# A change to a kernel

A Trainium2 kernel in raw Bass. Each change is traced through the code before it is run; then its result is given, and at the end why.

## The inputs

From the reference program:

~~~python
D_MODEL = 1024
BATCH = 1
SEQ = 512
DEPTH = 1
CONV_CH = D_MODEL
CONV_WIDTH = 31
HEAD_DIM = 64
N_Q_HEADS = D_MODEL // HEAD_DIM
N_KV_HEADS = N_Q_HEADS // 8
GROUP = N_Q_HEADS // N_KV_HEADS
WINDOW = 128
ROT_DIM = HEAD_DIM // 4
ROPE_THETA = 500000.0
W_CONV_COLS = 2 * CONV_CH
W_Q_COLS = N_Q_HEADS * HEAD_DIM
W_KV_COLS = N_KV_HEADS * HEAD_DIM
W_GATE_COLS = 2 * D_MODEL
IN_COLS = W_CONV_COLS + W_Q_COLS + 2 * W_KV_COLS + W_GATE_COLS
N_EXPERTS = 32
TOP_K = 4
D_EXPERT = D_MODEL
SWIGLU_LIMIT = 7.0
SWIGLU_ALPHA = 1.702
EXPERT_BLOCK = 128
RMS_EPS = 1e-5
LN_EPS = 1e-5
kernel_name = "hybrid_conformer_swa_sink_moe_block"
F32 = jnp.float32
_drawn_inputs = setup_inputs
def setup_inputs(seed: int = 0) -> dict:
    key = jax.random.key(seed)
    ks = jax.random.split(key, 20)
    L, D, C, E, F = DEPTH, D_MODEL, CONV_CH, N_EXPERTS, D_EXPERT
    nrm = lambda k, shape, fan: jax.random.normal(k, shape, F32) * (fan ** -0.5)
    x = jax.random.normal(ks[0], (BATCH, SEQ, D), F32)
    positions = jnp.broadcast_to(jnp.arange(SEQ, dtype=jnp.int32), (BATCH, SEQ))
    return {
        "x": x,
        "positions": positions,
        "g_mix_norm": 1.0 + 0.02 * jax.random.normal(ks[1], (L, D), F32),
        "w_in": nrm(ks[2], (L, D, IN_COLS), D),
        "w_dw": nrm(ks[3], (L, CONV_WIDTH, C), CONV_WIDTH),
        "b_dw": 0.01 * jax.random.normal(ks[4], (L, C), F32),
        "g_conv_ln": 1.0 + 0.02 * jax.random.normal(ks[5], (L, C), F32),
        "b_conv_ln": 0.01 * jax.random.normal(ks[6], (L, C), F32),
        "w_conv_out": nrm(ks[7], (L, C, D), C),
        "attn_sinks": 0.5 * jax.random.normal(ks[8], (L, N_Q_HEADS), F32),
        "w_attn_out": nrm(ks[9], (L, N_Q_HEADS * HEAD_DIM, D), N_Q_HEADS * HEAD_DIM),
        "w_out": nrm(ks[10], (L, D, D), D),
        "g_ffn_norm": 1.0 + 0.02 * jax.random.normal(ks[11], (L, D), F32),
        "w_router": nrm(ks[12], (L, D, E), D),
        "b_router": 0.01 * jax.random.normal(ks[13], (L, E), F32),
        "w_mlp1": nrm(ks[14], (L, E, D, 2 * F), D),
        "b_mlp1": 0.01 * jax.random.normal(ks[15], (L, E, 2 * F), F32),
        "w_mlp2": nrm(ks[16], (L, E, F, D), F),
        "b_mlp2": 0.01 * jax.random.normal(ks[17], (L, E, D), F32),
        "g_final": 1.0 + 0.02 * jax.random.normal(ks[18], (D,), F32),
    }
def setup_inputs(seed=0):
    import zlib
    import numpy as np
    out = dict(_drawn_inputs(seed))
    spreads = {}
    factors = {'b_conv_ln': 2.803, 'attn_sinks': 5.901, 'b_mlp1': 8.0, 'b_mlp2': 8.0, 'g_final': 2.906}
    for name, (base, spread) in spreads.items():
        noise = np.random.default_rng([zlib.crc32(name.encode()), seed]).standard_normal(out[name].shape)
        drawn = base * np.exp(spread * noise) if base else spread * noise
        out[name] = __import__('jax').numpy.asarray(drawn.astype(out[name].dtype))
    for name, factor in factors.items():
        out[name] = (out[name] * factor).astype(out[name].dtype)
    return out
~~~

## The kernel

This version passes the check below. Parts that the changes do not touch are left out, as marked.

~~~python
from contextlib import ExitStack
import numpy as np
import concourse.bass as bass
from concourse import mybir
F32 = mybir.dt.float32
F32R = mybir.dt.float32r
BF16 = mybir.dt.bfloat16
I32 = mybir.dt.int32
ALU = mybir.AluOpType
ACT = mybir.ActivationFunctionType
AX = mybir.AxisListType
P = 128
D = 1024
SEQ = 512
TT = SEQ // P
KB = D // P
TAPS = 31
TAPS_V = 25
TAPS_P = TAPS - TAPS_V
HALO = TAPS - 1
CW = SEQ + HALO
HEADS = 16
KV = 2
HD = 64
WIN = 128
SCALE = HD ** -0.5
EPS = 1e-5
E = 32
TOPK = 4
CAP = 96
G = 32
NG = CAP // G
K_EACH = 4
PAIRS = KB // 2
FC = 256
LIMIT = 7.0
ALPHA = 1.702
MORE = (SEQ * TOPK) // CAP
NSLOT = 4
LIST = 3
I_MEAN, I_VAR = 7, 11
NU = 16
C_CONV, C_Q, C_KV, C_GATE, C_COUT, C_AOUT, C_WOUT, N_CHUNK = 0, 16, 24, 28, 44, 52, 60, 68
SKIP = (26, 27)
C_LATE = C_COUT - 2
def used(n):
    return n + 1 if isinstance(n, int) and n < SKIP[0] else n + 1 - len(SKIP)
def loads(n):
    return n // NSLOT + 1 - (n > SKIP[0] and n % NSLOT >= SKIP[0] % NSLOT)
def upper(t, n):
    return (t.hi_early if n < C_LATE else t.hi_late)[(used(n) - 1) % 2]
def gate_bank(n):
    return {C_COUT - 3: 6, C_COUT - 2: 7, C_COUT - 1: 6}.get(n, n % NSLOT)
K_ID, K_MEAN, K_ONE, K_ROT, K_MASK = 0, 128, 256, 384, 512
K_FREQ = K_MASK + 512
K_HALFPI = K_FREQ + 1
K_P = K_HALFPI + 1
K_E = K_P + 1
K_TILE = K_E + E
K_SEG = K_TILE + TT
K_W = K_SEG + P
B_TRI, B_ONE, B_SLOT = 0, 128, 256
HOT = NG * P + CAP
PLACE = (0, 2 * G, G)
B_TOK = B_SLOT + HOT
B_W = B_TOK + TT * 3
V_DW, V_BDW, V_GLN, V_BLN, V_GMIX, V_BR = 0, 248, 256, 264, 272, 280
V_W = 281
TWO_PI = 2.0 * np.pi
PI_A = 6.28125
PI_B = float(np.floor((TWO_PI - PI_A) * 2**20) / 2**20)
PI_C = float(TWO_PI - PI_A - PI_B)
ROUND = 1.5 * 2.0**23
MASKED = -1e30
TAP_AT = {first + x: (block, x) for block, first in enumerate((4, 8, 12, 15, 19, 23, 26, 31)) for x in range(3)}
TAP_AT.update({28 + x: (6, x) for x in range(3)})
del TAP_AT[26], TAP_AT[27]
SUM_AT = {18: (1, 2), 22: (3,), 30: (4, 5), 34: (6,), 35: (7,)}
UNROUTED = 4096.0
NOWHERE = 1024.0
ROWS = SEQ * TOPK
SKIPPED = 4096.0
# ... lines 83 to 85 left out
    def __init__(self, eng, sem):
        self.eng, self.sem, self.n = eng, sem, 0
    def add(self, ins):
        ins.then_inc(self.sem, 1)
        self.n += 1
    def sync(self, back=0, base=0):
        self.eng.wait_ge(self.sem, base + self.n - back)
    def link(self, ins, base=0):
        self.add(ins)
        self.sync(0, base)
def at(ap3, i):
    return ap3[:, bass.ds(i, 1), :].rearrange("p a n -> p (a n)")
def flat(x):
    return x[:, :, :].rearrange("p a n -> p (a n)")
def halves(ap, n):
    return ap.rearrange("p (a n) -> p a n", n=n)
def rotated(t, j):
    return t.kT[:, j, WIN:] if j < KV else t.qT[:, j - KV, :]
def bias_part(x):
    return x % TT, x // TT, (0, 1, 2, 3, 6, 7, 0, 1)[x]
def gated_bias(pe, t, x):
    j, c, b = bias_part(x)
    pe.matmul(t.bank[b][:, :], t.gT[:, j, :], t.b2[:, c * SEQ:(c + 1) * SEQ], start=True, stop=True).then_inc(t.s_bias, 1)
def heads_of(ap, u):
    hp, blk = (u // 8) * 4 + (u % 2) * 2, (u // 2) % 4
    return ap[:, hp:hp + 2, blk * WIN:(blk + 1) * WIN]
def dense_half(nc, t):
# ... lines 113 to 115 left out
    with nc.Block() as block:
        @block.sync
        def _(sp):
            for q in range(4):
                sp.dma_start(t.xT[:, 2 * q:2 * q + 2, :], t.d_xT[:, 2 * q:2 * q + 2, :]).then_inc(t.s_xT[q], 16)
            for s in range(NSLOT):
                sp.dma_start(t.wring[:, s, :], t.d_dense[s]).then_inc(t.s_w[s], 16)
                if s == 1:
                    sp.dma_start(t.kf[:, :], t.d_kf).then_inc(t.s_kf, 16)
            with sp.Fori(1, C_KV // NSLOT) as r:
                for s in range(NSLOT):
                    sp.wait_ge(t.s_prod, (r - 1) * NSLOT + s + 1)
                    sp.dma_start(t.wring[:, s, :], t.d_dense[bass.ds(r * NSLOT + s, 1)].rearrange("a p n -> (a p) n")).then_inc(t.s_w[s], 16)
            for n in range(C_KV, C_GATE + NSLOT):
                if n not in SKIP:
# ... lines 131 to 133 left out
            with sp.Fori(C_GATE // NSLOT + 1, N_CHUNK // NSLOT) as r:
                for s in range(NSLOT):
                    sp.wait_ge(t.s_prod, (r - 1) * NSLOT + s - 1)
                    sp.dma_start(t.wring[:, s, :], t.d_dense[bass.ds(r * NSLOT + s, 1)].rearrange("a p n -> (a p) n")).then_inc(t.s_w[s], 16)
            sp.wait_ge(t.s_prod, used(C_WOUT - 1))
            sp.dma_start(t.h[:, :, :], t.d_x.rearrange("(a p) d -> p a d", p=P)).then_inc(t.s_x, 16)
            sp.wait_ge(t.s_merge, 2 * KB)
            for q in range(PAIRS - 1):
                sp.dma_start(t.w1[:, 2 * q:2 * q + 2, :], t.d_w1[0, q]).then_inc(t.s_w1[q], 16)
            for q in range(2):
                sp.dma_start(t.w2[:, 2 * q:2 * q + 2, :, :], t.d_w2[0, q]).then_inc(t.s_w2[q], 16)
            sp.wait_ge(t.s_prod, used(N_CHUNK - 1))
            sp.dma_start(t.w1[:, KB - 2:KB, :], t.d_w1[0, PAIRS - 1]).then_inc(t.s_w1[PAIRS - 1], 16)
            for j in range(TT):
                sp.wait_ge(t.s_u2, j + 1)
# ... lines 149 to 151 left out
        def _(pool):
# ... lines 153 to 155 left out
            def weight_rest(slot, hi, count):
                pool.wait_ge(t.s_whi, count)
                pool.tensor_tensor(t.wlo[:, slot, :], t.wring[:, slot, :], hi.bitcast(F32), ALU.subtract).then_inc(t.s_wlo, 1)
            def rest(x, hi, lo, k, count):
                pool.wait_ge(t.s_hi, count)
                pool.tensor_tensor(lo[:, k, :], x[:, k, :], hi[:, k, :].bitcast(F32), ALU.subtract).then_inc(t.s_lo, 1)
            def add_rows(which, rows, k):
                if k > 1:
                    pool.wait_ge(t.s_csum, which * (KB - 1) + k - 1)
                total = t.csum[:, which, :]
                pool.tensor_tensor(total, rows[:, 0, :] if k == 1 else total, rows[:, k, :], ALU.add).then_inc(t.s_csum, 1)
            def add_conv(k):
                pool.wait_ge(t.s_conv, k + 1)
                add_rows(0, t.cv, k)
            for n in range(2):
                weight_rest(n, upper(t, n), n + 1)
            def third_sum(i, part):
                for x in range(max(1, 2 * part), 2 * part + 2):
                    pool.wait_ge(t.s_tapped, i * TAPS_P + x + 1)
                    pool.wait_ge(t.s_third, i * (TAPS_P - 1) + x - 1)
                    pool.tensor_tensor(t.odd[:, :], t.odd[:, :], t.xcos[:, x % 2, :], ALU.add).then_inc(t.s_third, 1)
            for n in range(2, C_COUT):
# ... lines 178 to 183 left out
                for k in {I_MEAN + 2: range(1, 4), I_MEAN + 3: range(4, KB)}.get(n - C_GATE, ()):
                    pool.wait_ge(t.s_lnsq, k + 1)
                    add_rows(1, t.xT, k)
                i = n - C_GATE - I_MEAN - 1
                for j in range(2 * i, 2 * i + 2) if 0 <= i < 5 else ():
# ... lines 189 to 207 left out
        def _(act):
            act.dma_start(t.chan[:, :], t.d_chan).then_inc(t.s_chan, 16)
            def weight_upper(slot, hi, loaded):
                act.wait_ge(t.s_w[slot], loaded)
                act.activation(hi, t.wring[:, slot, :], ACT.Copy).then_inc(t.s_whi, 1)
            act.wait_ge(t.s_eps, 1)
            act.activation(t.nv1[:, 0:1], t.eps[:, 0:1], ACT.Sqrt).then_inc(t.s_root, 1)
            for k in range(0, KB, 2):
                act.wait_ge(t.s_xT[k // 2], 16)
                act.activation(t.uT[:, k, :], t.xT[:, k, :], ACT.Square).then_inc(t.s_sq, 1)
            weight_upper(0, upper(t, 0), 16)
            act.wait_ge(t.s_stat, 1)
# ... lines 220 to 230 left out
            def rotary_tables():
                act.wait_ge(t.s_ang, 2)
                act.activation(t.sin[:, :], t.ang[:, :], ACT.Sin).then_inc(t.s_rope, 1)
                act.activation(t.cos[:, :], t.cos[:, :], ACT.Sin, bias=t.kf[:, K_HALFPI:K_HALFPI + 1], scale=-1.0).then_inc(t.s_rope, 1)
            def taps(i, part):
                for x in range(2 * part, 2 * part + 2):
                    k = TAPS_V + x
                    if x == 0:
                        act.wait_ge(t.s_tap, i * (TAPS_V + 2) + 1)
                    if i == 0 and x == 1:
                        act.wait_ge(t.s_rope, 2)
                    if x and (i or x > 2):
                        act.wait_ge(t.s_third, i * (TAPS_P - 1) + max(x - 2, 0))
                    act.activation(t.xcos[:, x % 2, :] if x else t.odd[:, :], t.cT[:, i, k:k + SEQ], ACT.Copy,
                                   scale=t.chan[:, V_DW + i * TAPS + k:V_DW + i * TAPS + k + 1]).then_inc(t.s_tapped, 1)
# ... lines 246 to 272 left out
            def exponentials(u):
                act.wait_ge(t.s_max, u + 1)
                for x in range(4):
                    act.activation(t.sm[:, u % 2, x, :], t.sm[:, u % 2, x, :], ACT.Exp, bias=t.negm[:, u, x:x + 1],
                                   scale=SCALE, accum_out=t.rsum[:, u, x:x + 1]).then_inc(t.s_exp, 1)
                act.activation(t.esink[:, u, :], t.esink[:, u, :], ACT.Exp).then_inc(t.s_exp, 1)
            def upper_rows(ks):
                for k in ks:
                    act.wait_ge(t.s_ln, k + 1)
                    act.activation(t.cv_hi[:, k, :], t.cv[:, k, :], ACT.Copy).then_inc(t.s_hi, 1)
            for n in range(C_GATE, C_COUT):
# ... lines 284 to 304 left out
                for k in range(4 * (i - I_MEAN), 4 * (i - I_MEAN) + 4) if i in (I_MEAN, I_MEAN + 1) else ():
                    act.wait_ge(t.s_cent, k + 1)
                    act.activation(t.xT[:, k, :], t.cv[:, k, :], ACT.Square).then_inc(t.s_lnsq, 1)
                for k in range(4 * (i - I_VAR), 4 * (i - I_VAR) + 4) if i in (I_VAR, I_VAR + 1) else ():
                    act.wait_ge(t.s_lnt, k + 1)
                    act.activation(t.xT[:, k, :], t.cv[:, k, :], ACT.Sigmoid, bias=t.chan[:, V_BLN + k:V_BLN + k + 1],
                                   scale=t.chan[:, V_GLN + k:V_GLN + k + 1]).then_inc(t.s_lns, 1)
                    act.wait_ge(t.s_lns, k + 1)
# ... lines 313 to 361 left out
        def _(pe):
            def parts(out, lhs_hi, lhs_lo, rhs_hi, rhs_lo, start, stop):
                for i, (a, b) in enumerate(((lhs_hi, rhs_hi), (lhs_lo, rhs_hi), (lhs_hi, rhs_lo))):
                    mm = pe.matmul(out, a, b, start=start and i == 0, stop=stop and i == 2)
                return mm
            def upper_terms(s, ks):
                for k in ks:
                    if s == 0:
                        pe.wait_ge(t.s_hi, k + 1)
                    pe.matmul(bank[s][:, :], upper(t, s)[:, k * P:(k + 1) * P], t.u_hi[:, k, :], start=(k == 0), stop=False)
                    pe.matmul(bank[s][:, :], t.wlo[:, s, k * P:(k + 1) * P], t.u_hi[:, k, :], start=False, stop=False)
            def lower_terms(s):
                for k in range(KB):
                    if s == 0:
                        pe.wait_ge(t.s_lo, k + 1)
                    mm = pe.matmul(bank[s][:, :], upper(t, s)[:, k * P:(k + 1) * P], t.u_lo[:, k, :], start=False, stop=(k == KB - 1))
                mm.then_inc(t.s_prod, 1)
            def product(out, s, hi, count, rhs_hi, rhs_lo, ks=range(KB)):
                pe.wait_ge(t.s_wlo, count)
                for k in ks:
                    mm = parts(out, hi[:, k * P:(k + 1) * P], t.wlo[:, s, k * P:(k + 1) * P], rhs_hi[:, k, :], rhs_lo[:, k, :], k == 0, k == KB - 1)
                if KB - 1 in ks:
                    mm.then_inc(t.s_prod, 1)
            def scores(u):
# ... lines 386 to 392 left out
                for x in range(2):
                    for half in range(2):
                        rows = slice(half * HD, half * HD + HD)
                        mm = pe.matmul(bank[2 * (u % 2) + half][:, x * 2 * WIN:(x + 1) * 2 * WIN], t.qT[rows, hp + x, blk * WIN:(blk + 1) * WIN],
                                       t.kT[rows, kv, blk * WIN:(blk + 2) * WIN], start=True, stop=True)
                mm.then_inc(t.s_score, 1)
            pe.wait_ge(t.s_mean, 1)
# ... lines 400 to 410 left out
            for s in range(2, NSLOT):
                product(bank[s][:, :], s, upper(t, s), s + 1, t.u_hi, t.u_lo)
            with pe.Fori(1, C_KV // NSLOT) as r:
                for s in range(NSLOT):
                    pe.wait_ge(t.s_evac, r * 4 + s - 3)
# ... lines 416 to 420 left out
            for n in range(C_GATE, C_COUT):
                s, i = n % NSLOT, n - C_GATE
                if i == I_MEAN:
                    pe.wait_ge(t.s_csum, KB - 1)
                    pe.matmul(bank[6][:, :], t.kf[:, K_MEAN:K_MEAN + P], t.csum[:, 0, :], start=True, stop=True).then_inc(t.s_stat, 1)
                if i == I_VAR:
                    pe.wait_ge(t.s_csum, 2 * (KB - 1))
                    pe.matmul(bank[7][:, :], t.kf[:, K_MEAN:K_MEAN + P], t.csum[:, 1, :], start=True, stop=True).then_inc(t.s_stat, 1)
                pe.wait_ge(t.s_evac, used(n - NSLOT if n - NSLOT not in SKIP else n - 2 * NSLOT))
                if n == C_COUT - 3:
# ... lines 431 to 443 left out
                if i >= I_MEAN:
                    for j in range(2 * (i - I_MEAN), min(2 * (i - I_MEAN) + 2, KB + KV)):
                        if j >= 2:
                            pe.wait_ge(t.s_rot, j - 1)
                        else:
                            pe.wait_ge(t.s_v, 1)
                        pe.matmul(bank[4 + j % 2][:, :], t.kf[:, K_ROT:K_ROT + P], rotated(t, j), start=True, stop=True).then_inc(t.s_swap, 1)
            def turn_probs(u):
                pe.wait_ge(t.s_prob, u + 1)
                for kt in (1, 0):
                    if u:
                        pe.wait_ge((t.s_ept0, t.s_ept1)[kt], u)
                    for x in range(4):
                        mm = pe.transpose(bank[4 + kt][:, x * P:(x + 1) * P], t.sm[:, u % 2, x, kt * P:(kt + 1) * P], ident)
                    mm.then_inc(t.s_pt, 1)
# ... lines 459 to 471 left out
            def half_product(x):
                n = C_COUT + x // 2
                if x < 2:
                    pe.wait_ge(t.s_lo, KB + 4 * x + 4)
                elif x % 2 == 0:
                    pe.wait_ge(t.s_merge, x // 2)
                product(bank[7][:, :], n % NSLOT, upper(t, n), used(n), t.cv_hi, t.cv_lo, ks=range(x % 2 * 4, x % 2 * 4 + 4))
# ... lines 479 to 527 left out
            selb = t.selb[:, :, :]
            pe.matmul(halves(bank[6][:, 0:TT * E], E), t.kb[:, B_TRI:B_TRI + P], selb, start=True, stop=False)
            for j in range(TT - 1):
                for i in range(j + 1, TT):
                    mm = pe.matmul(bank[6][:, i * E:(i + 1) * E], t.kb[:, B_ONE:B_ONE + P], t.selb[:, j, :], start=False, stop=(j == TT - 2))
            mm.then_inc(t.s_route, 1)
            for j in range(TT):
# ... lines 535 to 543 left out
            for c in range(LIST):
                mm = pe.matmul(bank[7][0:1, c * P:(c + 1) * P], t.listcol[:, c:c + 1], ident, start=True, stop=True)
            mm.then_inc(t.s_listrow, 1)
            pe.wait_ge(t.s_diag, 1)
            pe.matmul(bank[4][:, 0:P], t.kf[:, K_ONE:K_ONE + P], t.diag[:, :], start=True, stop=True).then_inc(t.s_first, 1)
        @block.vector
        def _(dve):
# ... lines 551 to 553 left out
            for q in range(KB // 2):
                k = 2 * q + 1
                dve.wait_ge(t.s_xT[q], 16)
                dve.tensor_tensor(t.uT[:, k, :], t.xT[:, k, :], t.xT[:, k, :], ALU.mult).then_inc(t.s_sqodd, 1)
                dve.wait_ge(t.s_sqodd, q + 1)
                dve.wait_ge(t.s_sq, q + 1)
# ... lines 560 to 563 left out
            for k in range(KB):
                dve.scalar_tensor_tensor(t.uT[:, k, :], t.xT[:, k, :], t.chan[:, V_GMIX + k:V_GMIX + k + 1], t.rstd[:, :],
                                         ALU.mult, ALU.mult).then_inc(t.s_uT, 1)
            for k in range(KB):
# ... lines 568 to 581 left out
            dve.wait_ge(t.s_zero, 1)
            with dve.Fori(0, KB) as i:
                conv = Chain(dve, t.s_tap)
                base = i * (TAPS_V + 2)
                row, even, odd = at(t.cv, i), bank[5][:, :], bank[6][:, :]
                def tap(k):
                    return t.cT[:, bass.ds(i, 1), k:k + SEQ].rearrange("p a n -> p (a n)")
                def weight(k):
                    return t.chan[:, bass.ds(i * TAPS + V_DW + k, 1)]
                dve.wait_ge(t.s_evac, i * 2 + 2)
                conv.link(dve.tensor_tensor(tap(HALO), tap(HALO), at(t.gates, i + KB), ALU.mult), base)
                conv.add(dve.tensor_scalar(even, tap(0), weight(0), t.chan[:, bass.ds(i + V_BDW, 1)], ALU.mult, ALU.add))
                conv.add(dve.tensor_scalar(odd, tap(1), weight(1), None, ALU.mult))
                for k in range(2, TAPS_V):
# ... lines 596 to 640 left out
            def output_rest(u):
                dve.wait_ge(t.s_eo, u + 1)
                dve.tensor_tensor(heads_of(t.o_lo, u), halves(bank[6][:, 0:2 * WIN], WIN), heads_of(t.o_hi, u).bitcast(F32), ALU.subtract).then_inc(t.s_olo, 1)
            def gate_conv(k):
                dve.wait_ge(t.s_prod, used(C_COUT + k))
                dve.tensor_tensor(t.mix[:, k, :], bank[7][:, :], t.gates[:, k, :], ALU.mult).then_inc(t.s_merge, 1)
            def probabilities(u):
                dve.wait_ge(t.s_exp, 5 * (u + 1))
                step.link(dve.tensor_tensor(t.rsum[:, u, :], t.rsum[:, u, :], t.esink[:, u, :], ALU.add))
                step.link(dve.reciprocal(t.rsum[:, u, :], t.rsum[:, u, :]))
                for x in range(4):
                    step.add(dve.tensor_scalar(t.sm[:, u % 2, x, :], t.sm[:, u % 2, x, :], t.rsum[:, u, x:x + 1], None, ALU.mult))
                step.sync()
                dve.sem_inc(t.s_prob, 1)
            def silu(k):
                dve.wait_ge(t.s_lna, k + 1)
                dve.tensor_tensor(t.cv[:, k, :], t.cv[:, k, :], t.xT[:, k, :], ALU.mult).then_inc(t.s_ln, 1)
            for k in range(KB):
                silu(k)
# ... lines 660 to 682 left out
            def residual(j):
                if j < TT - 1:
                    dve.wait_ge(t.s_rows, j + 1)
                else:
                    dve.wait_ge(t.s_prod, used(N_CHUNK - 1))
                for c in range(2):
                    dve.tensor_tensor(t.h[:, j, c * SEQ:(c + 1) * SEQ], t.h[:, j, c * SEQ:(c + 1) * SEQ], bank[2 * j + c][:, :], ALU.add).then_inc(t.s_h, 1)
            def normed(j):
                dve.wait_ge(t.s_root, 5 + j)
                step.link(dve.reciprocal(t.ss[:, j:j + 1], t.ss[:, j:j + 1]))
                dve.scalar_tensor_tensor(t.u2[:, j, :], t.h[:, j, :], t.ss[:, j:j + 1], t.gffn[:, :], ALU.mult, ALU.mult).then_inc(t.s_u2, 1)
# ... lines 694 to 717 left out
            def running(out, x):
                step.link(dve.tensor_tensor_scan(flat(out), t.kf[:, K_SEG:K_SEG + P], flat(x), 0.0, ALU.mult, ALU.add))
# ... lines 720 to 755 left out
            step.link(dve.tensor_reduce(before, t.below[:, :], AX.X, ALU.add))
            step.link(dve.tensor_scalar(own, own, float(E - 1), pnum, ALU.min, ALU.subtract))
            step.link(dve.tensor_tensor(own, own, isx, ALU.mult))
            step.add(dve.tensor_scalar(t.listcol[:, 0:1], own, pnum, None, ALU.add))
            step.link(dve.tensor_tensor(extra, extra, before, ALU.subtract))
            step.link(dve.tensor_scalar(extra, extra, 1.0, float(CAP), ALU.add, ALU.mult))
            step.link(dve.tensor_tensor(extra, extra, isx, ALU.mult))
            step.link(dve.tensor_scalar(isx, pnum, t.run[:, E - 1:E], float(E), ALU.subtract, ALU.is_ge))
            step.link(dve.scalar_tensor_tensor(extra, isx, NOWHERE, extra, ALU.mult, ALU.add))
            step.add(dve.tensor_scalar(t.listcol[:, 1:2], t.run[:, E - 1:E], pnum, float(E), ALU.subtract, ALU.add))
            step.link(dve.tensor_scalar(own, own, pnum, None, ALU.add))
            step.link(dve.tensor_scalar(t.below[:, :], t.kf[:, K_E:K_E + E], own, None, ALU.is_equal))
            step.link(dve.tensor_tensor(t.below[:, :], t.below[:, :], t.cnt[:, :], ALU.mult))
            step.link(dve.tensor_reduce(own, t.below[:, :], AX.X, ALU.add))
            step.link(dve.tensor_tensor(own, own, extra, ALU.subtract))
            step.link(dve.tensor_scalar(t.listcol[:, 2:3], own, 0.0, None, ALU.max))
            dve.sem_inc(t.s_list, 1)
            dve.tensor_scalar(t.diag[:, :], ident, extra, None, ALU.mult).then_inc(t.s_diag, 1)
            dve.wait_ge(t.s_listrow, 1)
            step.link(dve.tensor_copy(t.lists[:, :], bank[7][0:1, 0:LIST * P]))
            for j in range(TT):
                step.add(dve.tensor_copy(t.bring[:, j, :, 0:3], t.kb[:, B_TOK + 3 * j:B_TOK + 3 * j + 3].unsqueeze(1).to_broadcast([P, E, 3])))
            dve.wait_ge(t.s_gate, 1)
            dve.wait_ge(t.s_gT, TT)
            step.link(dve.tensor_copy(t.bring[:, :, :, 3], t.gate[:, :, :]))
            step.link(dve.tensor_tensor(t.gate[:, :, :], t.gate[:, :, :], t.bring[:, :, :, 3], ALU.subtract))
            step.link(dve.tensor_copy(t.bring[:, :, :, 4], t.gate[:, :, :]))
            step.link(dve.tensor_tensor(t.gate[:, :, :], t.gate[:, :, :], t.bring[:, :, :, 4], ALU.subtract))
            step.link(dve.tensor_copy(t.bring[:, :, :, 5], t.gate[:, :, :]))
            dve.wait_ge(t.s_first, 1)
            dve.tensor_copy(t.first[:, :], bank[4][:, 0:P]).then_inc(t.s_efirst, 1)
def mixture(nc, t):
    bank = t.bank
    ident = t.kf[:, K_ID:K_ID + P]
    PT, PX, PY = (5, 0, 1), (3, 4), (6, 7)
    with nc.Block() as block:
        def expert_of(eng, i):
            return eng.value_load(t.lists[0:1, bass.ds(i, 1)], min_val=0, max_val=E - 1)
        def piece_count(eng):
            return eng.value_load(t.lists[0:1, P:P + 1], min_val=E, max_val=E + MORE)
        @block.sync
        def _(sp):
            n = piece_count(sp)
            last = sp.value_load(t.lists[0:1, P + 1:P + 2], min_val=E - 1, max_val=E + MORE - 1)
            sp.dma_start(t.gfin[:, :], t.d_gfin.partition_broadcast(P)).then_inc(t.s_fin, 16)
            with sp.Fori(1, n) as i:
                e = expert_of(sp, i)
                for q in range(PAIRS):
                    sp.wait_ge(t.s_w1used, i * PAIRS + (q + 1 - PAIRS))
                    sp.dma_start(t.w1[:, 2 * q:2 * q + 2, :], t.d_w1[bass.ds(e, 1), q].rearrange("e p a n -> (e p) a n")).then_inc(t.s_w1[q], 16)
                for q in range(2):
                    sp.wait_ge(t.s_w2used, i * 2 + (q - 1))
                    sp.dma_start(t.w2[:, 2 * q:2 * q + 2, :, :],
                                 t.d_w2[bass.ds(e, 1), q].rearrange("e p j a n -> (e p) j a n")).then_inc(t.s_w2[q], 16)
            sp.wait_ge(t.s_scat, last * 16)
            for r in range(TOPK - 1):
                if r:
                    sp.wait_ge(t.s_w1used, last * PAIRS + r)
                sp.dma_start(t.early[r], t.d_y4[:, :, r, :]).then_inc(t.s_early[r], 16)
            sp.wait_ge(t.s_sum, TT)
            sp.wait_ge(t.s_scat, n * 16)
            for j in range(TT):
                sp.dma_start(t.u2[:, j, :], t.d_y4[:, j, TOPK - 1, :]).then_inc(t.s_hin[j], 16)
            for j in range(TT):
                sp.wait_ge(t.s_res, j + 1)
                sp.dma_start(t.out[j * P:(j + 1) * P, :], t.u2[:, j, :]).then_inc(t.s_out, 16)
            sp.wait_ge(t.s_out, 16 * TT)
        @block.gpsimd
        def _(pool):
            n = piece_count(pool)
            def gather():
                pool.indirect_dma_start(out=t.xg[:, :], out_offset=None, in_=t.d_u2, in_offset=bass.IndirectOffsetOnAxis(ap=t.gidx[:, 0:1], axis=0),
                                        bounds_check=SEQ - 1, oob_is_err=False).then_inc(t.s_gather, 16)
            pool.memset(t.xg[:, :], 0.0).then_inc(t.s_blank, 1)
            pool.wait_ge(t.s_blank, 2)
            pool.wait_ge(t.s_gidx, 1)
            gather()
            pool.wait_ge(t.s_gidx, 2)
            pool.wait_ge(t.s_xt, 2)
            gather()
            with pool.Fori(0, n) as i:
                pool.wait_ge(t.s_gidx, i + 3)
                pool.wait_ge(t.s_xt, i * 2 + 4)
                pool.sem_inc(t.s_go, 1)
                gather()
                pool.wait_ge(t.s_ysb, i * NG + NG + 1)
                pool.wait_ge(t.s_sidx, i + 1)
                pool.sem_inc(t.s_go, 1)
                pool.indirect_dma_start(out=t.d_y, out_offset=bass.IndirectOffsetOnAxis(ap=t.sidx[:, 0:1], axis=0), in_=t.ysb[:, :],
                                        in_offset=None, bounds_check=ROWS - 1, oob_is_err=False).then_inc(t.s_scat, 16)
            pool.wait_ge(t.s_gather, n * 16 + 32)
            pool.wait_ge(t.s_scat, n * 16)
        @block.scalar
        def _(act):
            n = piece_count(act)
            def turn(i):
                act.wait_ge(t.s_xt, i * 2 + 1)
                act.activation(t.xe[:, 0:4, :], halves(bank[PX[0]][:, 0:4 * CAP], CAP), ACT.Copy).then_inc(t.s_xe, 1)
            turn(0)
            with act.Fori(0, n) as i:
                act.wait_ge(t.s_spread, i + 1)
                act.wait_ge(t.s_hfree, i * NG + NG)
                for half in range(2):
                    act.activation(t.b1[:, half * FC:(half + 1) * FC], bank[PY[half]][:, FC:], ACT.Copy).then_inc(t.s_b1, 1)
                for g in range(NG):
                    act.wait_ge(t.s_glu, i * NG + g + 1)
                    act.activation(t.sig[:, g, :], t.hb[:, g, 0:FC], ACT.Sigmoid, scale=ALPHA).then_inc(t.s_sig, 1)
                    if g == 1:
                        turn(i + 1)
                act.wait_ge(t.s_scat, i * 16)
                for g in range(NG):
                    if g < NG - 1:
                        act.wait_ge(t.s_y, i * (NG - 1) + g + 1)
                    else:
                        act.wait_ge(t.s_w2used, i * 2 + 2)
                    for c in range(4):
                        token = slice(c * G, (c + 1) * G)
                        out = act.activation(t.ysb[PLACE[g]:PLACE[g] + G, c * FC:(c + 1) * FC], bank[PY[g % 2]][token, 0:FC], ACT.Copy,
                                             scale=t.sgate[token, bass.ds(i * NG + g, 1)])
                    out.then_inc(t.s_ysb, 1)
            act.activation(t.nv1[:, 0:1], t.eps[:, 0:1], ACT.Sqrt).then_inc(t.s_froot, 1)
            for j in range(TT):
                act.wait_ge(t.s_sum, (TOPK - 1) * TT + j + 1)
                act.activation(t.u2[:, j, :], t.h[:, j, :], ACT.Square, accum_out=t.ss[:, j:j + 1]).then_inc(t.s_fss, 1)
                act.wait_ge(t.s_fss, j + 1)
                act.activation(t.ss[:, j:j + 1], t.ss[:, j:j + 1], ACT.Sqrt, bias=t.eps[:, 0:1], scale=1.0 / D).then_inc(t.s_froot, 1)
        @block.tensor
        def _(pe):
            n = piece_count(pe)
            def dispatch(i):
                e = expert_of(pe, i)
                pe.wait_ge(t.s_hot, i + 1)
                for g in range(NG):
                    for j in range(TT):
                        pe.matmul(bank[5][:, 4 * g:4 * g + 3], t.hot[:, j, g * P:(g + 1) * P], t.bring[:, j, bass.ds(e, 1), 3:6].rearrange("p a n -> p (a n)"),
                                  start=(j == 0), stop=(j == TT - 1))
                for j in range(TT):
                    mm = pe.matmul(bank[5][0:CAP, 32:39], t.hot[:, j, NG * P:], t.bring[:, j, bass.ds(e, 1), 0:7].rearrange("p a n -> p (a n)"),
                                   start=(j == 0), stop=(j == TT - 1), tile_position=(0, 0))
                mm.then_inc(t.s_disp, 1)
            def spread_bias(i):
                pe.wait_ge(t.s_pick, i + 1)
                for half in range(2):
                    mm = pe.matmul(bank[PY[half]][:, FC:], t.pick[:, :], t.b1all[:, half * FC:(half + 1) * FC], start=True, stop=True)
                mm.then_inc(t.s_spread, 1)
            def turn(i):
                pe.wait_ge(t.s_gather, i * 16 + 16)
                for c in range(2):
                    for x in range(4):
                        k = 4 * c + x
                        mm = pe.transpose(bank[PX[c]][:, x * CAP:(x + 1) * CAP], t.xg[0:CAP, k * P:(k + 1) * P], ident[0:CAP, 0:CAP])
                    mm.then_inc(t.s_xt, 1)
            def up(k, g):
                for c in range(4):
                    cols = t.w1[:, k, :].rearrange("p (a n) -> p a n", a=2)[:, :, c * FC:(c + 1) * FC]
                    mm = pe.matmul(halves(bank[g][c * G:(c + 1) * G, :], FC), t.xe[:, k, PLACE[g]:PLACE[g] + G], cols,
                                   start=(k == 0), stop=(k == KB - 1), tile_position=(0, c * G))
                return mm
            def after(sem):
                pe.matmul(bank[5][0:G, 2 * P:2 * P + 1], ident[:, 0:G], ident[:, 0:1], start=True, stop=True).then_inc(sem, 1)
            def turn_act(i, g):
                pe.wait_ge(t.s_a, i * NG + g + 1)
                for x in range(2):
                    mm = pe.transpose(bank[PT[g]][:, x * P:(x + 1) * P], t.a[:, g, x * P:(x + 1) * P], ident)
                mm.then_inc(t.s_at, 1)
            def down(i, g, last):
                pe.wait_ge(t.s_ae, i * NG + g + 2)
                pe.wait_ge(t.s_ysb, i * NG + (2 if g == 2 else 1))
                if g == 0:
                    pe.wait_ge(t.s_b1, i * 2 + 2)
                for b in range(4):
                    if g == 0 and b % 2 == 0:
                        pe.wait_ge(t.s_w2[b // 2], i * 16 + 16)
                    for x in range(2):
                        for c in range(4):
                            mm = pe.matmul(bank[PY[g % 2]][c * G:(c + 1) * G, 0:FC], t.aT[:, g, x, b * G:(b + 1) * G], t.w2[:, b, x, c * FC:(c + 1) * FC],
                                           start=(b == 0 and x == 0), stop=(b == 3 and x == 1), tile_position=(0, c * G))
                    if g == last and b % 2:
                        mm.then_inc(t.s_w2used, 1)
                    if b == 2 and g < last:
                        turn_act(i, g + 1)
                        if g + 2 == NG - 1 and last < NG - 1:
                            after(t.s_at)
                if g < last:
                    mm.then_inc(t.s_y, 1)
            def work(i, groups):
                last = groups - 1
                for k in range(K_EACH):
                    if k % 2 == 0:
                        pe.wait_ge(t.s_w1[k // 2], i * 16 + 16)
                    for g in range(groups):
                        mm = up(k, g)
                    if k % 2:
                        mm.then_inc(t.s_w1used, 1)
                    if k == 1:
                        pe.wait_ge(t.s_slots, i + 3)
# ... lines 952 to 954 left out
                for g in range(groups):
# ... lines 956 to 958 left out
                    for k in range(K_EACH, KB):
                        if g == 0 and k % 2 == 0:
                            pe.wait_ge(t.s_w1[k // 2], i * 16 + 16)
                        mm = up(k, g)
                        if g == last and k % 2:
                            mm.then_inc(t.s_w1used, 1)
                    if g < last:
                        mm.then_inc(t.s_up, 1)
                if groups < NG:
# ... lines 968 to 970 left out
                turn(i + 1)
                down(i, 0, last)
                down(i, 1, last)
                if groups == NG:
                    down(i, 2, last)
                else:
                    after(t.s_y)
# ... lines 978 to 986 left out
            pe.wait_ge(t.s_acc, 2 * TT)
            with pe.Fori(0, n) as i:
                pe.wait_ge(t.s_xe, i * 2 + 2)
                pe.wait_ge(t.s_hfree, i * NG + NG)
                pe.wait_ge(t.s_ae, i * NG + 1)
                tokens = pe.value_load(t.lists[0:1, bass.ds(i + 2 * P, 1)], min_val=0, max_val=SEQ)
                with pe.If(tokens > (NG - 1) * G):
                    work(i, NG)
                with pe.Else():
                    work(i, NG - 1)
        @block.vector
        def _(dve):
# ... lines 999 to 1002 left out
            def find(i, chain, base):
                e = expert_of(dve, i)
                for j in range(TT):
                    ins = dve.tensor_scalar(t.hot[:, j, :], t.kb[:, B_SLOT:B_SLOT + HOT], t.first[:, bass.ds(i, 1)],
                                            t.place[:, j, bass.ds(e, 1)], ALU.add, ALU.is_equal)
                    if j < TT - 1:
                        chain.add(ins)
                chain.sync(0, base)
                ins.then_inc(t.s_hot, 1)
            def slots(i, chain, base):
# ... lines 1013 to 1024 left out
                chain.link(dve.tensor_tensor(t.slot[:, :, 0], t.slot[:, :, 0], t.slot[:, :, 1], ALU.add), base)
                chain.add(dve.tensor_tensor(t.srow[:, bass.ds(i, 1)], row, spare, ALU.add))
                chain.link(dve.tensor_tensor(t.sgate[:, bass.ds(i * NG, NG)], t.slot[:, :, 0], t.slot[:, :, 2], ALU.add), base)
            def pick(i):
                e = expert_of(dve, i)
                dve.tensor_copy(halves(t.pick[:, :], G), t.kf[:, bass.ds(e * 4 + K_ID, 4)].unsqueeze(2).to_broadcast([P, 4, G])).then_inc(t.s_pick, 1)
            def turn(i):
                dve.wait_ge(t.s_xt, i * 2 + 2)
                dve.tensor_copy(t.xe[:, 4:8, :], halves(bank[PX[1]][:, 0:4 * CAP], CAP)).then_inc(t.s_xe, 1)
            def gated(i, g, chain, base):
                if g < NG - 1:
                    dve.wait_ge(t.s_up, i * (NG - 1) + g + 1)
                else:
                    dve.wait_ge(t.s_w1used, i * PAIRS + PAIRS)
                if g == 0:
                    dve.wait_ge(t.s_b1, i * 2 + 2)
# ... lines 1041 to 1046 left out
            def swiglu(i, g):
                dve.wait_ge(t.s_sig, i * NG + g + 1)
                dve.tensor_tensor(t.a[:, g, :], t.a[:, g, :], t.sig[:, g, :], ALU.mult).then_inc(t.s_a, 1)
            def turned(i, g):
                dve.wait_ge(t.s_at, i * NG + g + 1)
                dve.tensor_copy(t.aT[:, g, :, :], halves(bank[PT[g]][:, 0:2 * P], P)).then_inc(t.s_ae, 1)
# ... lines 1053 to 1066 left out
            STEPS = 3 + 7 + 2 * NG
            with dve.Fori(0, n) as i:
                step, base = Chain(dve, t.s_step), i * STEPS
                find(i + 2, step, base)
# ... lines 1071 to 1074 left out
                dve.wait_ge(t.s_scat, i * 16)
                dve.tensor_copy(t.sidx[:, :], t.srow[:, bass.ds(i, 1)]).then_inc(t.s_sidx, 1)
                for g in range(NG):
                    gated(i, g, step, base)
# ... lines 1079 to 1090 left out
            def total(j):
                dve.wait_ge(t.s_hin[j], 16)
                dve.tensor_tensor(t.h[:, j, :], t.h[:, j, :], t.u2[:, j, :], ALU.add).then_inc(t.s_sum, 1)
            def normed(j):
                dve.wait_ge(t.s_froot, j + 2)
                dve.reciprocal(t.ss[:, j:j + 1], t.ss[:, j:j + 1]).then_inc(t.s_frec, 1)
                dve.wait_ge(t.s_frec, j + 1)
                dve.scalar_tensor_tensor(t.u2[:, j, :], t.h[:, j, :], t.ss[:, j:j + 1], t.gfin[:, :], ALU.mult, ALU.mult).then_inc(t.s_res, 1)
# ... lines 1099 to 1104 left out
def build(nc, io):
    with ExitStack() as ctx:
        t = Tensors()
        t.d_kf = io["d_kf"]
        t.d_kb = io["d_kb"]
        t.d_dense = io["d_dense"]
        t.d_chan = io["d_chan"]
        t.d_x = io["d_x"]
        t.d_xT = io["d_xT"]
        t.d_pos = io["d_pos"]
        t.d_sinks = io["d_sinks"]
        t.d_wr = io["d_wr"]
        t.d_gffn = io["d_gffn"]
        t.d_gfin = io["d_gfin"]
        t.d_b2 = io["d_b2"]
        t.d_b1 = io["d_b1"]
        t.d_w1 = io["d_w1"]
        t.d_w2 = io["d_w2"]
        t.out = io["out"]
        def sb(name, shape, dt=F32):
            return ctx.enter_context(nc.sbuf_tensor(name, shape, dt))
        def rounded(name, shape):
            tensor = sb(name, shape)
            place = nc.sbuf_base - 4 * shape[1]
            return tensor, nc.alloc_sbuf_tensor_at(name + "_r", tuple(shape), F32R, offset=place)
        def sem(name):
            return ctx.enter_context(nc.semaphore(name))
        def sems(name, n):
            return [sem(f"{name}_{i}") for i in range(n)]
        t.d_y = nc.dram_tensor("y_rows", (ROWS, D), F32, kind="Internal").ap()
        t.d_y4 = t.d_y.rearrange("(j p r) n -> p j r n", p=P, r=TOPK)
        t.d_u2 = nc.dram_tensor("u2_rows", (SEQ, D), F32, kind="Internal").ap()
        big, big_r = rounded("big", [P, 24576])
        t.w1 = big[:, 0:16384].rearrange("p (k n) -> p k n", k=KB)
        t.w2 = big[:, 16384:24576].rearrange("p (j a n) -> p j a n", j=4, a=2)
        t.qT = halves(big[:, 0:4096], SEQ)
        t.gates = halves(big[:, 4096:12288], SEQ)
        t.cT = halves(big[:, 12288:12288 + KB * CW], CW)
        t.cv = halves(big[:, 16640:20736], SEQ)
        t.kT = halves(big[:, 20736:22016], SEQ + WIN)
        t.v = halves(big[:, 22016:22656], P)
        t.vT = big[:, 22656:23168]
        t.csum = big[:, 23168:24192].rearrange("p (a n) -> p a n", n=512)
        t.cv_hi = t.mix_hi = halves(big_r[:, 12288:16384], SEQ)
        t.cv_lo = halves(big_r[:, 16640:20736], SEQ)
        xT, xT_r = rounded("xT", [P, 4096])
        t.xT = halves(xT[:, :], SEQ)
        t.u2 = halves(xT[:, :], D)
        t.early = (t.u2, halves(big[:, 0:4096], D), halves(big[:, 4096:8192], D))
        t.o_lo = halves(xT_r[:, :], SEQ)
        uT, uT_r = rounded("uT", [P, 4096])
        t.uT = halves(uT[:, :], SEQ)
        t.h = halves(uT[:, :], D)
        t.o_hi = t.u_lo = halves(uT_r[:, :], SEQ)
        ring, ring_r = rounded("ring", [P, 4096])
        t.wring, t.wlo = halves(ring[:, :], D), halves(ring_r[:, :], D)
        t.xg = ring[:, 0:1024]
        t.xe = halves(ring[:, 1024:1792], CAP)
        t.hb = halves(ring[:, 1792:3328], 2 * FC)
        t.sig = halves(ring[:, 3328:4096], FC)
        mix, mix_r = rounded("mix", [P, 4096])
        t.mix = t.u2T = halves(mix[:, :], SEQ)
        t.u_hi = t.mix_lo = halves(mix_r[:, :], SEQ)
        t.a = halves(mix[:, 0:768], FC)
        t.aT = mix[:, 768:1536].rearrange("p (g x n) -> p g x n", g=NG, x=2)
        t.ysb = mix[0:CAP, 1536:2560]
        t.hot = halves(mix[:, 2560:2560 + TT * HOT // 2].bitcast(BF16), HOT)
        sm, sm_r = rounded("sm", [P, 2048])
        t.sm = sm[:, :].rearrange("p (u x n) -> p u x n", u=2, x=4)
        t.gffn, t.b2 = sm[:, 0:1024], sm[:, 1024:2048]
        t.gfin = t.gffn
        t.hi_early = (sm_r[:, 0:1024], sm_r[:, 1024:2048])
        pT = sb("pT", [P, 1024])
        t.pT, t.b1all = pT[:, :].rearrange("p (k x n) -> p k x n", k=2, x=4), pT[:, 0:2 * FC]
        rope, rope_r = rounded("rope", [P, 1024])
        t.sin, t.cos, t.kb32 = rope[:, 0:512], rope[:, 512:1024], rope[:, 0:B_W]
        angles, angles_r = rounded("angles", [P, 1024])
        t.ang, t.pos_i = angles[:, 0:512], angles[:, 512:1024].bitcast(I32)
        t.xcos = halves(angles[:, :], 512)
        t.hi_late = (rope_r[:, :], angles_r[:, :])
        t.rstd, t.odd, t.b1 = (sb(x, [P, 512]) for x in ("rstd", "odd", "b1"))
        t.kf, t.kb, t.chan = sb("kf", [P, K_W]), sb("kb", [P, B_W], BF16), sb("chan", [P, V_W])
        t.sinks, t.wr, t.eps = sb("sinks_sb", [P, HEADS]), sb("wr", [P, KB * E]), sb("eps", [P, 1])
        t.negm, t.rsum, t.esink, t.mx = (sb(x, [P, NU, 4]) for x in ("negm", "rsum", "esink", "mx"))
        t.ss, t.nv1, t.room = (sb(x, [P, TT]) for x in ("ss", "nv1", "room"))
        t.lT, t.diag, t.first = (sb(x, [P, P]) for x in ("lT", "diag", "first"))
        t.gT = halves(t.odd[:, :], P)
        t.pick = t.lT
        t.logits, t.sel, t.tie, t.rank, t.gexp, t.gate, t.place = (
            sb(x, [P, TT, E]) for x in ("logits", "sel", "tie", "rank", "gexp", "gate", "place"))
        t.late = t.logits
        t.selb, t.top = sb("selb", [P, TT, E], BF16), sb("top", [P, TT, 8])
        t.cnt, t.more, t.run, t.below = (sb(x, [P, E]) for x in ("cnt", "more", "run", "below"))
        t.tmp, t.listcol, t.lists = sb("tmp", [P, 4]), sb("listcol", [P, LIST]), sb("lists", [1, LIST * P], I32)
        t.bring = sb("bring", [P, TT, E, 8], BF16)
        t.slot, t.rowf, t.gidx, t.sidx = sb("slot", [P, NG, 3]), sb("rowf", [CAP, 9]), sb("gidx", [P, 1], I32), sb("sidx", [CAP, 1], I32)
        t.srow, t.sgate = sb("srow", [CAP, 64]), sb("sgate", [P, NG * 64])
        t.bank = [ctx.enter_context(nc.psum_tensor(f"bank{i}", [P, 512], F32)) for i in range(8)]
# ... lines 1203 to 1226 left out
        t.s_gated = sem("s_gated")
        t.s_cent = sem("s_cent")
        t.s_lnt = sem("s_lnt")
        t.s_lns = sem("s_lns")
        t.s_ln = sem("s_ln")
        t.s_max = sem("s_max")
        t.s_exp = sem("s_exp")
        t.s_pt = sem("s_pt")
        t.s_pv = sem("s_pv")
        t.s_ept0 = sem("s_ept0")
        t.s_ept1 = sem("s_ept1")
        t.s_eo = sem("s_eo")
        t.s_late = sem("s_late")
        t.s_h = sem("s_h")
        t.s_ss = sem("s_ss")
        t.s_ut = sem("s_ut")
        t.s_eut0 = sem("s_eut0")
        t.s_eut1 = sem("s_eut1")
        t.s_top = sem("s_top")
        t.s_gexp = sem("s_gexp")
        t.s_uT = sem("s_uT")
        t.s_rot = sem("s_rot")
        t.s_swap = sem("s_swap")
        t.s_conv = sem("s_conv")
        t.s_masked = sem("s_masked")
        t.s_score = sem("s_score")
        t.s_prob = sem("s_prob")
        t.s_merge = sem("s_merge")
        t.s_u2 = sem("s_u2")
        t.s_route = sem("s_route")
        t.s_lt = sem("s_lt")
        t.s_sel = sem("s_sel")
        t.s_gate = sem("s_gate")
        t.s_gT = sem("s_gT")
        t.s_acc = sem("s_acc")
        t.s_bias = sem("s_bias")
        t.s_diag = sem("s_diag")
        t.s_first = sem("s_first")
        t.s_efirst = sem("s_efirst")
        t.s_dve = sem("s_dve")
        t.s_tap = sem("s_tap")
        t.s_third = sem("s_third")
        t.s_tapped = sem("s_tapped")
        t.s_zero = sem("s_zero")
        t.s_scat = sem("s_scat")
        t.s_x = sem("s_x")
        t.s_u2out = sem("s_u2out")
        t.s_list = sem("s_list")
        t.s_listrow = sem("s_listrow")
        t.s_rows = sem("s_rows")
        t.s_xcos = sem("s_xcos")
        t.s_lna = sem("s_lna")
        t.s_blank = sem("s_blank")
        t.s_sum = sem("s_sum")
        t.s_w1used = sem("s_w1used")
        t.s_w2used = sem("s_w2used")
        t.s_gather = sem("s_gather")
        t.s_gidx = sem("s_gidx")
        t.s_xt = sem("s_xt")
        t.s_ysb = sem("s_ysb")
        t.s_sidx = sem("s_sidx")
        t.s_xe = sem("s_xe")
        t.s_pick = sem("s_pick")
        t.s_b1 = sem("s_b1")
        t.s_spread = sem("s_spread")
        t.s_passed = sem("s_passed")
        t.s_glu = sem("s_glu")
        t.s_sig = sem("s_sig")
        t.s_y = sem("s_y")
        t.s_hot = sem("s_hot")
        t.s_disp = sem("s_disp")
        t.s_a = sem("s_a")
        t.s_at = sem("s_at")
        t.s_ae = sem("s_ae")
        t.s_hfree = sem("s_hfree")
        t.s_up = sem("s_up")
        t.s_slots = sem("s_slots")
        t.s_pre = sem("s_pre")
        t.s_step = sem("s_step")
        t.s_go = sem("s_go")
        t.s_fin = sem("s_fin")
        t.s_res = sem("s_res")
        t.s_out = sem("s_out")
        t.s_fss = sem("s_fss")
        t.s_froot = sem("s_froot")
        t.s_frec = sem("s_frec")
        t.s_xT = sems("s_xT", 4)
        t.s_w = sems("s_w", NSLOT)
        t.s_w1 = sems("s_w1", PAIRS)
        t.s_w2 = sems("s_w2", 2)
        t.s_early = sems("s_early", TOPK - 1)
# ... lines 1318 to 1353 left out
def lay_out(a):
    def blocks(w):
        n = w.shape[1] // P
        return w.reshape(KB, P, n, P).transpose(2, 1, 0, 3).reshape(n, P, KB * P)
    def by_channel(v):
        return v.reshape(KB, P).T
# ... lines 1360 to 1367 left out
    router_bias = np.tile(a["b_router"][0], TT).reshape(P, 1)
# ... lines 1369 to 1371 left out
    return {
# ... lines 1373 to 1377 left out
        "d_b2": np.tile(a["b_mlp2"][0], (TT, 1)), "d_b1": b1,
        "d_w1": a["w_mlp1"][0].reshape(E, PAIRS, 2, P, 2 * D).transpose(0, 1, 3, 2, 4),
        "d_w2": a["w_mlp2"][0].reshape(E, 2, 2, 2, P, D).transpose(0, 1, 4, 2, 3, 5),
    }
def kernel(**inputs):
    import concourse.bacc as bacc
    from concourse.bass_utils import run_bass_kernel_spmd as run
    arrays = {k: np.ascontiguousarray(v) for k, v in lay_out({k: np.asarray(v) for k, v in inputs.items()}).items()}
    nc = bacc.Bacc("TRN2", target_bir_lowering=False, num_devices=1)
    io = {name: nc.dram_tensor(f"in_{name}", x.shape, mybir.dt.from_np(x.dtype), kind="ExternalInput").ap() for name, x in arrays.items()}
    io["out"] = nc.dram_tensor("out_rows", (SEQ, D), F32, kind="ExternalOutput").ap()
    build(nc, io)
    r = run(nc, [{f"in_{k}": v for k, v in arrays.items()}], core_ids=[0])
    return r.results[0]["out_rows"].reshape(1, SEQ, D)
~~~

## The check

Each version is built for the chip and then run in the instruction-level simulator with its race detector on. The run must end, and the outputs must be finite and agree with the reference within bounds. A version can fail by a data race, a semaphore race, a deadlock, NaN or inf, wrong values, a read of memory that it has not written, or a refusal by the build. The simulator fills memory that was never written with NaN and refuses most reads of bytes that still belong to an earlier tile. The race detector takes semaphore waits and drains, with what follows from them, as order. Queue order serves between TensorE's matmuls and transposes, except in the row-tile case below; on another engine it does not order a compute instruction's write after an earlier compute instruction's read, whatever the distance. It also counts as data races, when nothing orders them, two engines on one PSUM bank and 32-partition quadrant, reads included; two matmuls from different row tiles of one tiling mode into one bank and quadrant; and two Pool instructions in which different Q7 cores both read or both write the same 16 partitions, the cores being counted from each operand's start partition. A wait on an engine's compute instruction covers its earlier compute instructions. Most reads of SBUF or PSUM bytes last written under another tensor's name are refused, padding included.

## Change 1, to the kernel above

~~~diff
--- before.py
+++ after.py
@@ -798,15 +798,24 @@
             n = piece_count(sp)
             last = sp.value_load(t.lists[0:1, P + 1:P + 2], min_val=E - 1, max_val=E + MORE - 1)
             sp.dma_start(t.gfin[:, :], t.d_gfin.partition_broadcast(P)).then_inc(t.s_fin, 16)
-            with sp.Fori(1, n) as i:
+            def first_pair(i):
                 e = expert_of(sp, i)
-                for q in range(PAIRS):
-                    sp.wait_ge(t.s_w1used, i * PAIRS + (q + 1 - PAIRS))
+                sp.dma_start(t.ahead[:, :, :], t.d_w1[bass.ds(e, 1), 0].rearrange("e p a n -> (e p) a n")).then_inc(t.s_ahead, 16)
+            def others(i, done):
+                e = expert_of(sp, i)
+                for q in range(1, PAIRS):
+                    sp.wait_ge(t.s_w1used, done * PAIRS + (q + 1))
                     sp.dma_start(t.w1[:, 2 * q:2 * q + 2, :], t.d_w1[bass.ds(e, 1), q].rearrange("e p a n -> (e p) a n")).then_inc(t.s_w1[q], 16)
                 for q in range(2):
-                    sp.wait_ge(t.s_w2used, i * 2 + (q - 1))
+                    sp.wait_ge(t.s_w2used, done * 2 + (q + 1))
                     sp.dma_start(t.w2[:, 2 * q:2 * q + 2, :, :],
                                  t.d_w2[bass.ds(e, 1), q].rearrange("e p j a n -> (e p) j a n")).then_inc(t.s_w2[q], 16)
+            first_pair(1)
+            with sp.Fori(0, last - 1) as i:
+                others(i + 1, i)
+                sp.wait_ge(t.s_w1[0], i * 16 + 32)
+                first_pair(i + 2)
+            others(last, sp.value_load(t.lists[0:1, P + 2:P + 3], min_val=E - 2, max_val=E + MORE - 2))
             sp.wait_ge(t.s_scat, last * 16)
             for r in range(TOPK - 1):
                 if r:
@@ -833,16 +842,24 @@
             pool.wait_ge(t.s_gidx, 2)
             pool.wait_ge(t.s_xt, 2)
             gather()
-            with pool.Fori(0, n) as i:
+            last = pool.value_load(t.lists[0:1, P + 1:P + 2], min_val=E - 1, max_val=E + MORE - 1)
+            def serve(i, follows):
                 pool.wait_ge(t.s_gidx, i + 3)
                 pool.wait_ge(t.s_xt, i * 2 + 4)
                 pool.sem_inc(t.s_go, 1)
                 gather()
+                if follows:
+                    pool.wait_ge(t.s_ahead, i * 16 + 16)
+                    pool.wait_ge(t.s_w1used, i * PAIRS + 1)
+                    pool.tensor_copy(t.w1[:, 0:2, :], t.ahead[:, :, :]).then_inc(t.s_w1[0], 16)
                 pool.wait_ge(t.s_ysb, i * NG + NG + 1)
                 pool.wait_ge(t.s_sidx, i + 1)
                 pool.sem_inc(t.s_go, 1)
                 pool.indirect_dma_start(out=t.d_y, out_offset=bass.IndirectOffsetOnAxis(ap=t.sidx[:, 0:1], axis=0), in_=t.ysb[:, :],
                                         in_offset=None, bounds_check=ROWS - 1, oob_is_err=False).then_inc(t.s_scat, 16)
+            with pool.Fori(0, last) as i:
+                serve(i, True)
+            serve(last, False)
             pool.wait_ge(t.s_gather, n * 16 + 32)
             pool.wait_ge(t.s_scat, n * 16)
         @block.scalar
@@ -1150,6 +1167,7 @@
         xT, xT_r = rounded("xT", [P, 4096])
         t.xT = halves(xT[:, :], SEQ)
         t.u2 = halves(xT[:, :], D)
+        t.ahead = halves(xT[:, :], 2 * D)
         t.early = (t.u2, halves(big[:, 0:4096], D), halves(big[:, 4096:8192], D))
         t.o_lo = halves(xT_r[:, :], SEQ)
         uT, uT_r = rounded("uT", [P, 4096])
@@ -1269,6 +1287,7 @@
         t.s_tapped = sem("s_tapped")
         t.s_zero = sem("s_zero")
         t.s_scat = sem("s_scat")
+        t.s_ahead = sem("s_ahead")
         t.s_x = sem("s_x")
         t.s_u2out = sem("s_u2out")
         t.s_list = sem("s_list")
~~~

### Trace

**Step 1. The hunks.**
- SP, `mixture`: `Fori(1, n)` becomes `first_pair(1)`, `Fori(0, last - 1)` and a final `others(last, ...)`. Touches `t.ahead`, `t.w1` pairs 1 to 3, `t.w2`, `s_ahead`, `s_w1[q]`, `s_w2[q]`, and a new read of `lists[P + 2]`.
- Pool, `mixture`: the loop becomes `serve(i, True)` for 0 to last-1, then `serve(last, False)`. A new `tensor_copy` writes `t.w1[:, 0:2, :]` from `t.ahead` and adds 16 to `s_w1[0]`.
- `build`: `t.ahead = halves(xT[:, :], 2 * D)`, a view [128, 2, 2048] of all 4096 columns of `xT`, which `t.u2` also covers.
- `build`: one more semaphore, `s_ahead`.

**Step 2. Shapes and names.** A pair in `t.w1` is 2 × 2048 fp32, or 4096 columns. `t.ahead` has the same shape, dtype and start partition, and it adds no SBUF bytes. The copy is SBUF to SBUF on Pool, with no PSUM operand. DMA writes the bytes under `xT` and Pool reads them under `xT`. Pool writes under `big` and PE reads under `big`. Each Q7 core keeps its own 16 partitions, since both operands start at partition 0. These points close.

**Step 3. The new list value.** `listcol[:, 1:2]` holds `run - pnum + E`. Row entry P+0 is n, P+1 is n-1 = last, and P+2 is n-2 = last-1. Its range is 30 to E+MORE-2, as declared. It serves as `done` for piece `last`, which is correct.

**Step 4. SP counts by hand.** The old wait for piece i was `i*4 + q - 3`; the new one is `done*4 + q + 1` with done = i-1, which is the same number. For `w2`, old `i*2 + q - 1` equals new `(i-1)*2 + q + 1`.
Take n = 32, last = 31.
- Before the loop: `first_pair(1)`, so `s_ahead` reaches 16.
- Trip 0: `others(1, 0)`, wait `s_w1[0] >= 32`, `first_pair(2)`.
- Trip 15: `others(16, 15)`, wait `>= 272`, `first_pair(17)`.
- Last trip, 29: `others(30, 29)`, wait `>= 496`, `first_pair(31)`.
- Tail: `others(31, 30)`.

Pieces 1 to 31 are each loaded once.

**Step 5. Pool counts.** `s_w1[0]` starts at 16 from the dense half. Copy 0 waits `s_ahead >= 16` and `s_w1used >= 1`, and brings `s_w1[0]` to 32. PE's piece 1 waits `1*16 + 16 = 32`. Copy 15 waits 256 and 61 and gives 272, which is SP's trip 15 value. Copy 30 waits 496 and 121 and gives 512, which is PE's wait for piece 31. `serve(31, False)` has no copy. There are 31 loads and 31 copies, so the counts match.

**Step 6. Can the three engines wait in a ring?** Copy i needs load i+1, issued by SP in trip i-1, and PE's first pair of piece i. It stands behind `s_xt >= i*2+4`, given by `turn(i + 1)` inside piece i. PE's piece i needs copy i-1, not copy i. SP's wait after `others(i+1, i)` needs copy i, and `others` needs only PE's piece i. After copy i, Pool waits for `s_ysb` of piece i, which needs nothing from piece i+1's weights. No ring appears.

**Step 7. Is `w1` pair 0 overwritten too early?** `s_w1used >= i*4 + 1` comes from the k = 1 matmul of the last group, after every group has read k = 0 and 1. PE matmuls complete in order. The first dense-half load was waited on by PE before that increment. Copy i-1 is likewise behind PE's wait in piece i. The `then_inc` adds 16 at once from a compute instruction. The Trainium skill says compute semaphores step by 1, or can do so. Whether the builder takes 16 from a compute instruction is not shown, so a small risk of a refusal remains.

**Step 8. Is `xT` free at `first_pair(1)`?** The dense half stores `t.u2` to `d_u2` after `s_u2`. The store's wait may be among the unprinted lines 149 to 151, so it cannot be checked directly. The gather's printed waits name no `s_u2out`, although it reads `d_u2`. A completion wait therefore probably sits before it, but its place is unseen. The printed `mixture` lines use `xT` again only in the tail.

**Step 9. Is one load of `ahead` overwritten before its copy has read it?** For copies 0 to last-2, SP waits for `s_w1[0] >= i*16 + 32`, incremented by that very copy, before `first_pair(i + 2)`. With n = 32 that covers copies 0 to 29. Copy 30 reads `ahead` for piece 31, and nothing in `others(31, 30)` waits for it.

**Step 10. What writes `xT` after copy 30?** SP continues with `sp.wait_ge(t.s_scat, last * 16)` and then `sp.dma_start(t.early[r], ...)`. For r = 0 the `if r` wait is skipped, and `t.early[0]` is `t.u2`, the same 4096 columns of `xT` as `t.ahead`. This write needs copy 30's read to be finished.
- `others(31, 30)` waits for `s_w1used` up to 124 and `s_w2used` up to 62. Both belong to PE's piece 30, which does not depend on copy 30.
- `s_w1used >= 125` would follow PE's wait on `s_w1[0] >= 512` and so on copy 30, but it is asked for only at r = 1, after `early[0]` has been issued.
- `s_scat >= 496` is met by scatters 0 to 30. Scatter 30 stands after copy 30 in Pool's program.

**Step 11. Does scatter 30's completion cover copy 30?** The waits in front of the scatter are `s_ysb >= 94` and `s_sidx >= 31`, incremented by ACT and DVE in piece 30. Neither follows from copy 30. No wait on `s_w1[0]` and no drain stands between copy and scatter. `pool.sem_inc(t.s_go, 1)` is a separate increment. The Trainium skill says that an increment on a sequencer instruction does not signal completion of earlier engine work. `s_scat` is raised by the DMA's own writes, not by a Pool compute instruction, so the rule that a wait on an engine's compute instruction covers its earlier compute instructions does not plainly reach the copy. The Trainium skill's GPSIMD reference also says that consecutive Pool instructions are no barrier between Q7 cores. The kernel itself puts `pool.wait_ge(t.s_blank, 2)` between its `memset` of `xg` and the gather. Copy 30's read and `early[0]`'s write are therefore left unordered.

**Step 12. The other early rows.** `early[1]` and `early[2]` write `big[:, 0:8192]`, which is `w1` pairs 0 and 1. Their waits `last*4 + 1` and `last*4 + 2` follow PE's reads in piece 31, and PE waited for copy 30. These close. The later write of `t.u2` for the fourth row comes behind `s_sum`, hence behind `early`.

**Step 13. Weighing.** Counts, shapes and the ring check hold. The first fault met is at the tail: the DMA of `early[0]` into `xT` against the last Pool copy's read of `t.ahead`. Its only link is Pool queue order in front of a DMA. The values may still come out right, since the scatter waits for later work, but the detector asks for an order. What could save it is a detector that counts the Pool-issued scatter as covering the copy. The forecast is a data race on `xT`.

Verdict before the run: it fails with a data race (chance of passing: 27 in 100).

### Result

The version failed with a data race.

~~~text
RaceCondition: Single-core race (core 0)
WRITE(xT) without proper synchronization with prior op READ(xT) which is Pool instruction #249, but this WRITE is only synchronized with Pool instructions through #246. The current op is SDMA packets on HWDGE queue of SP (qSPDynamicHW) engines 0,1,2,3,4,5,6,7,8,9,10,11,12,13,14,15 (#269 on engine 0).
Prior Instruction I-4704 :  PL TensorCopy out=[dt.float32@big_set:[[24576, 128], [1, 4096]]] in=[dt.float32@xT_set:[[4096, 128], [1, 4096]]]  update:S[s_w1_0]+=16
Current Instruction I-4620 :  SP DMACopy wait:S[s_scat]>=R[SP_tmp_4617] out=[dt.float32@xT_set:[[4096, 128], [1024, 4], [1, 1024]]] in=[dt.float32@y_rows_set:[[4096, 128], [524288, 4], [1, 1024]]] queue=qSPDynamicHW mode=Copy oob_is_err=True cce_op=AluOpType.bypass single_packet=False ant_dge_precooked=True  update:S[s_early_0]+=16
~~~

## Trying a fix

Steps 9 to 11 found it: the read, Pool #249, is the last `tensor_copy` out of `t.ahead`, and the `early[0]` write's `s_scat` wait reaches only Pool #246. SP must wait for that copy's own increment, bringing `s_w1[0]` to `last * 16 + 16`.

~~~diff
--- before.py
+++ after.py
@@ -818,4 +818,5 @@
             others(last, sp.value_load(t.lists[0:1, P + 2:P + 3], min_val=E - 2, max_val=E + MORE - 2))
             sp.wait_ge(t.s_scat, last * 16)
+            sp.wait_ge(t.s_w1[0], last * 16 + 16)
             for r in range(TOPK - 1):
                 if r:
~~~

The dense load gives 16 and the copies 0 to last-1 give 16 each, so the awaited count is exactly the final one, and no later increment can disturb it. Scatter last-1 stands behind the last copy in Pool's program, so the new wait adds no ring. The earlier copies are covered by the loop's own wait. What remains is a later fault in the tail that this one hid, which seems unlikely because those waits are unchanged. Chance of passing: 90 in 100.

The patched version passed the check.

The pass confirms that the wait on `s_w1[0]` closes the race in the simulator; the patched version was not run on a chip. It cures the fault and keeps the whole change. A wait on `s_w1[0]` in `serve` in front of the scatter would be another place, but it would add a wait to every trip.

## Why change 1 failed

The rule: a DMA issued behind a Pool compute instruction, with no wait for that instruction and no drain between them, does not certify that instruction's completion. It comes from the message; the GPSIMD page of the Trainium skill supports it. Before the change no printed Pool instruction of `mixture` read `xT`, so the tail's `s_scat` wait had no such read to cover. On a chip, whether the bytes would ever be hurt is unclear.

The trace in hindsight. Steps 9 to 11 decided it, and they hold. With n = 32 the patched version waits for 31*16 + 16 = 512, the value that step 5 gives for copy 30. The result settles step 11's doubt about what the scatter's semaphore covers, and step 7's doubt about the build: the message shows the TensorCopy adding 16. Step 8 rested on unprinted lines, partly on a guess ("probably"); the patched version's pass shows no fault there in the simulator.

To carry over. When a Pool compute instruction reads a staging buffer that shares bytes with a later DMA target, check that the last trip's read, and not just the looped ones, is followed by a wait on that instruction's own semaphore or on something that follows from it, as `s_w1used >= 125` does here. A semaphore raised by a later DMA from the Pool queue does not stand in for it, unless Pool waited for the read, or drained, before it issued that DMA.
